# A change to a kernel

A Trainium2 kernel in raw Bass. Each change is traced through the code before it is run; then its result is given, and at the end why.

## The inputs

From the reference program:

~~~python
D_MODEL = 1024
BATCH = 1
SEQ = 512
DEPTH = 2
N_MIXERS = 2
NORM_EPS = 1e-6
MLA_HEADS = 8
MLA_Q_LORA = 384
MLA_KV_LORA = 256
MLA_NOPE = 128
MLA_ROPE = 64
MLA_V = 128
ROPE_THETA = 10000.0
ATTN_QBLOCK = 128
HG_HEADS = 8
HG_DK = D_MODEL // HG_HEADS
HG_DV = D_MODEL // HG_HEADS
HG_CHUNK = 64
PEER_HEADS = 8
PEER_NKEYS = 128
PEER_EXPERTS = PEER_NKEYS * PEER_NKEYS
PEER_QDIM = 256
PEER_HALF = PEER_QDIM // 2
PEER_TOPK = 16
PEER_TBLOCK = 128
kernel_name = 'hybrid_mla_hgrn2_peer'
_drawn_inputs = setup_inputs
def setup_inputs(seed: int = 0) -> dict:
    key = jax.random.key(seed)
    ks = jax.random.split(key, 20)
    n_a = (DEPTH + N_MIXERS - 1) // N_MIXERS
    n_b = DEPTH // N_MIXERS
    F = HG_HEADS * HG_DK
    E = HG_HEADS * HG_DV
    def nrm(k, shape, scale):
        return jax.random.normal(k, shape, jnp.float32) * scale
    def gain(k, shape):
        return 1.0 + 0.02 * jax.random.normal(k, shape, jnp.float32)
    return {
        'x': nrm(ks[0], (BATCH, SEQ, D_MODEL), 1.0),
        'positions': jnp.broadcast_to(jnp.arange(SEQ, dtype=jnp.int32), (BATCH, SEQ)),
        'ln_mix': gain(ks[1], (DEPTH, D_MODEL)),
        'ln_ffn': gain(ks[2], (DEPTH, D_MODEL)),
        'ln_final': gain(ks[3], (D_MODEL,)),
        'mla_w_in': nrm(ks[4], (n_a, D_MODEL, MLA_Q_LORA + MLA_KV_LORA + MLA_ROPE), D_MODEL ** -0.5),
        'mla_q_norm': gain(ks[5], (n_a, MLA_Q_LORA)),
        'mla_w_q_up': nrm(ks[6], (n_a, MLA_Q_LORA, MLA_HEADS * (MLA_NOPE + MLA_ROPE)), MLA_Q_LORA ** -0.5),
        'mla_kv_norm': gain(ks[7], (n_a, MLA_KV_LORA)),
        'mla_w_kv_up': nrm(ks[8], (n_a, MLA_KV_LORA, MLA_HEADS * (MLA_NOPE + MLA_V)), MLA_KV_LORA ** -0.5),
        'mla_w_out': nrm(ks[9], (n_a, MLA_HEADS * MLA_V, D_MODEL), (MLA_HEADS * MLA_V) ** -0.5),
        'hg_w_in': nrm(ks[10], (n_b, D_MODEL, 2 * F + 2 * E), D_MODEL ** -0.5),
        'hg_lb': nrm(ks[11], (DEPTH, F), 0.5),
        'hg_out_norm': gain(ks[12], (n_b, E)),
        'hg_w_out': nrm(ks[13], (n_b, E, D_MODEL), E ** -0.5),
        'peer_w_q': nrm(ks[14], (DEPTH, D_MODEL, PEER_HEADS * PEER_QDIM), D_MODEL ** -0.5),
        'peer_sub_keys': nrm(ks[15], (DEPTH, PEER_HEADS, 2, PEER_NKEYS, PEER_HALF), PEER_HALF ** -0.5),
        'peer_u': nrm(ks[16], (DEPTH, PEER_EXPERTS, D_MODEL), D_MODEL ** -0.5),
        'peer_v': nrm(ks[17], (DEPTH, PEER_EXPERTS, D_MODEL), (PEER_HEADS * PEER_TOPK) ** -0.5),
    }
def setup_inputs(seed=0):
    import zlib
    import numpy as np
    out = dict(_drawn_inputs(seed))
    spreads = {}
    factors = {'ln_mix': 3.158,
     'ln_ffn': 41.147,
     'ln_final': 9.027,
     'mla_q_norm': 8.0,
     'mla_kv_norm': 8.0,
     'hg_out_norm': 18.052}
    for name, (base, spread) in spreads.items():
        noise = np.random.default_rng([zlib.crc32(name.encode()), seed]).standard_normal(out[name].shape)
        drawn = base * np.exp(spread * noise) if base else spread * noise
        out[name] = __import__('jax').numpy.asarray(drawn.astype(out[name].dtype))
    for name, factor in factors.items():
        out[name] = (out[name] * factor).astype(out[name].dtype)
    return out
~~~

## The kernel

This version passes the check below. Parts that the changes do not touch are left out, as marked.

~~~python
from contextlib import ExitStack
import numpy as np
import concourse.bass as bass
from concourse import mybir
ALU = mybir.AluOpType
ACT = mybir.ActivationFunctionType
AX = mybir.AxisListType
F32 = mybir.dt.float32
F32R = mybir.dt.float32r
BF16 = mybir.dt.bfloat16
F16 = mybir.dt.float16
I32 = mybir.dt.int32
U32 = mybir.dt.uint32
P = 128
SEQ, DM = 512, 1024
TT = SEQ // P
KC = DM // P
HEADS = 8
EPS = 1e-6
Q_LORA, KV_LORA, NOPE, ROPE = 384, 256, 128, 64
QC, VC = Q_LORA // P, KV_LORA // P
Q_TILES = HEADS + HEADS * ROPE // P
PARTNER = [lane ^ 16 for lane in range(32)]
ATT_SCALE = float(NOPE + ROPE) ** -0.5
THETA = 10000.0
# ... lines 26 to 31 stand in the diff
SMALLEST_F = 2.0 ** -63
INV_2PI = 1.0 / (2.0 * np.pi)
ROUNDER = 12582912.0
TWO_PI = [6.28125, 0.0019350051879882812]
TWO_PI.append(2.0 * np.pi - TWO_PI[0] - TWO_PI[1])
PI_BELOW = 3.1415925
RING = 4
APART = 2
AFTER_VALUES = (TT - 1, *range(TT - 1))
GF = 4
GG = NKEYS // GF
DENSE_T = TT - 1
D = DENSE_T * P
FAR = TT - 1
QUADS = D // 4
HALF_QUADS = 8
HALF_TOK = 4 * HALF_QUADS
HALVES = QUADS // HALF_QUADS
ROWS = 6
EARLY_ROWS = 4
FIRST_GATHER = 12
FIRST_DVE_LOW = 36
ROUTES_AT = 38
FIRST_QUAD, END_QUAD = 41, 118
FAR_STEPS = NKEYS - 6
STREAM = [("z", 6), ("q_up", 5), ("k_up", 2), ("v_up", 2), ("mla_out", 8),
          ("pq0", 16), ("u0", NKEYS), ("v0", NKEYS),
          ("hg_q", 8), ("hg_f", 8), ("hg_i", 8), ("hg_g", 8), ("hg_out", 8),
          ("pq1", 16), ("u1", NKEYS), ("v1", NKEYS)]
BASE, N_TILES = {}, 0
for _name, _n in STREAM:
    BASE[_name] = N_TILES
    N_TILES += _n
C_ID, C_ONE, C_IOTA, C_CAUSAL, C_INV, C_SGN, C_COLS = 0, 128, 256, 384, 512, 513, 514
G_NAMES = [("mix0", KC), ("ffn0", KC), ("mix1", KC), ("ffn1", KC), ("q", QC), ("kv", VC), ("out", KC),
           ("lb0", KC), ("lb1", KC)]
G_AT, G_COLS = {}, 0
for _name, _n in G_NAMES:
    G_AT[_name] = G_COLS
    G_COLS += _n
ARENA = 26304
M_LEVEL, M_IOTA, M_PAIR, M_COLS = SEQ, SEQ + 8 * P, SEQ + 9 * P, SEQ + 9 * P + 2 * TOPK
GATE_UNIT = 4096.0
def quads_before(tile):
    return QUADS * min(max(tile - FIRST_QUAD, 0), END_QUAD - FIRST_QUAD) // (END_QUAD - FIRST_QUAD)
def dots_before(tile):
    first = FIRST_DVE_LOW - RING + 1
    return HK * min(max(tile - first, 0), NKEYS - first) // (NKEYS - first)
def dots_done_by(count):
    return next(t for t in range(NKEYS) if dots_before(t + 1) >= count)
def low_by_dve(n):
    return any(BASE[f"u{k}"] + FIRST_DVE_LOW <= n < BASE[f"v{k}"] + NKEYS for k in range(2))
def adds_before(step):
    return min(HK * step // FAR_STEPS, HK)
def lows_before(n):
    return sum(not low_by_dve(k) for k in range(n)), sum(low_by_dve(k) for k in range(n))
class Banks:
    def __init__(self):
        self.bank, self.before, self.ready, self.frees = {}, {}, {}, {}
        self.signals = 0
        self.count = {"act": 0, "dve": 0, "exp": 0, "state": 0, "kd": 0, "sum": 0, "spread": 0, "gate": 0}
        self.turn, self.last = {}, {}
    def add(self, key, frees, tile=None, banks=tuple(range(8))):
        n = self.turn.get(banks, 0)
        self.turn[banks] = n + 1
        bank = self.bank[key] = banks[n % len(banks)]
        self.before[key] = self.last.get(bank)
        self.last[bank] = key
        if tile is None:
            self.signals += 1
            self.ready[key] = ("ps_ready", self.signals)
        else:
            self.ready[key] = ("tile_used", tile + 1)
        self.count[frees] += 1
        self.frees[key] = (frees, self.count[frees])
SPREAD_AT = {(5, 6): 0, (6, 3): 1, (6, 6): 2, (7, 3): 3}
ROOTS = [(0, 4), (4, 7), (7, 8)]
def gate_parts(h, p):
    n = 8 * h + p
    return (2, 1, 2, 1, 1, 1, 0, 0)[(n - 4) % 8] if 4 <= n < 8 * HEADS - 4 else 0
def gate_finished(n):
    return n // 8 if n % 8 == 5 else None
def recurrence():
    part = 0
    while part < KC:
        yield "gate", 0, part
        part += 1
    for n in range(8 * HEADS + 2):
        h, p = divmod(n, 8)
        if n < 8 * HEADS:
            if p == 1:
                yield "kd", h, 0
            yield "a", h, p
            if p == 3:
                yield "st", h, 0
            if (h, p) in SPREAD_AT:
                yield "spread", SPREAD_AT[h, p], 0
            for k in range(gate_parts(h, p)):
                yield "gate", part // KC, part % KC
                part += 1
        if n >= 2 and (n - 2) % 8 == 7:
            yield "values", (n - 2) // 8, 0
            yield "ho", (n - 2) // 8, 0
        if n % 8 == 0 and n >= 16:
            yield "hss", n // 8 - 2, 0
    yield "spread", 4, 0
    yield "project", 0, 0
    yield "hss", HEADS - 1, 0
    yield "spread", 5, 0
    yield "spread", 6, 0
    yield "project", 2, 0
    yield "spread", 7, 0
def plan():
    b = Banks()
    def norm(k):
        for c in range(KC):
            b.add(("xT", k, c), "dve")
    def eight(name, last_tile, frees, banks=tuple(range(8))):
        for n in range(8):
            b.add((name, n), frees, last_tile if n == 7 else None, banks)
    norm(0)
    for m in range(6):
        b.add(("z", m), "dve" if m == 5 else "act", BASE["z"] + m)
        if m in (3, 5):
            b.add(("zss", m // 5), "sum")
    for m in range(Q_TILES):
        end = 3 * m + 2
        last = end % 8 == 7 or m == Q_TILES - 1
        b.add(("q_up", m), "act" if m < HEADS else "dve", BASE["q_up"] + end // 8 if last else None)
    for m in range(8):
        end = 2 * m + 1
        b.add(("k_up", m), "act", BASE["k_up"] + end // 8 if end % 8 == 7 else None)
    for n in range(8):
        b.add(("v_up", n), "act", BASE["v_up"] + VC - 1 if n == 7 else None, (3, 4, 5, 6, 7))
        if n == 1:
            for k in range(AHEAD):
                b.add(("s", k), "exp", None, (0, 1, 2, 3))
    for n in range(AHEAD, 4 * HEADS + AHEAD + 1):
        if n < 4 * HEADS:
            b.add(("s", n), "exp", None, (0, 1, 2, 3))
        if AHEAD <= n < 4 * HEADS + AHEAD:
            b.add(("pT", n - AHEAD), "act", None, (4, 5))
        if n > AHEAD and (n - AHEAD) % 4 == 0:
            b.add(("o", (n - AHEAD) // 4 - 1), "dve", None, (6, 7))
    eight("mla_out", BASE["mla_out"] + 7, "dve")
    def peer(layer):
        norm(2 * layer + 1)
        for n in range(17):
            if n < 16:
                b.add((f"pq{layer}", n), "act", BASE[f"pq{layer}"] + n)
            if n >= 1:
                b.add((f"sc{layer}", n - 1), "act")
        for n in range(2 * DENSE_T):
            b.add((f"v{layer}", n), "dve", BASE[f"v{layer}"] + NKEYS - 1 if n == 2 * DENSE_T - 1 else None,
                  (4, 5, 6, 7, 0, 1))
    peer(0)
    norm(2)
    for n in range(8):
        b.add(("hg_q", n), "act", BASE["hg_q"] + n)
    for n in range(8):
        b.add(("hg_f", n), "act", BASE["hg_f"] + n)
    eight("hg_i", BASE["hg_i"] + 7, "act", (2, 3, 6, 0, 1, 4, 5, 7))
    for what, h, p in recurrence():
        if what == "a":
            b.add(("a", h, p), "dve", None, (0, 1))
        elif what == "gate":
            if p == 0:
                b.add(("hg_g", h), "gate", BASE["hg_g"] + h, (6,))
        elif what not in ("values", "project"):
            b.add((what, h), *{"spread": ("spread", None, (4,)), "kd": ("kd", None, (4,)), "st": ("state", None, (5,)),
                               "ho": ("act", None, (7,)), "hss": ("sum", None, (5,))}[what])
    eight("hg_out", BASE["hg_out"] + 7, "dve", (0, 1, 2, 3, 6, 7, 5, 4))
    peer(1)
    return b
def model(nc, x, pos, consts, masks, gains, fgain, frows, mla_t, hg_t, pq_t, keys_t, u_t, u_rows, v_t, out):
    jobs = plan()
    ctx = ExitStack()
    with ctx:
        def sb(name, shape, dt=F32):
            return ctx.enter_context(nc.sbuf_tensor(name, shape, dt))
        sems = {}
        def sem(name):
            if name not in sems:
                sems[name] = ctx.enter_context(nc.semaphore(name))
            return sems[name]
        acts_dram = nc.dram_tensor("acts_dram", [NKEYS, P, D], F32, kind="Internal").ap()
        gates_dram = nc.dram_tensor("gates_dram", [GG, P, HALVES, GF, HALF_TOK], F32, kind="Internal").ap()
        PS = ctx.enter_context(nc.psum_tensor("PS", [P, 8, 512], F32))
        w_raw = sb("w_raw", [P, RING, 1024])
        w_hi = sb("w_hi", [P, RING, 1024], F32R)
        w_lo = sb("w_lo", [P, RING, 1024], F32R)
        x_hi = sb("x_hi", [P, KC, SEQ], F32R)
        x_lo = sb("x_lo", [P, KC, SEQ], F32R)
        resid = sb("resid", [P, TT, DM])
        const = sb("const", [P, C_COLS])
        mask_bits = sb("mask_bits", [P, M_COLS], mybir.dt.uint16)
        mask = mask_bits[:, :].bitcast(BF16)
        gain = sb("gain", [P, G_COLS])
        stat = sb("stat", [P, 16])
        arena = sb("arena", [P, ARENA])
        row_top, row_rec, row_bias, row_sum = (
            [stat[:, AHEAD * n + k:AHEAD * n + k + 1] for k in range(AHEAD)] for n in range(4))
        ident = const[:, C_ID:C_ID + P]
        ones = const[:, C_ONE:C_ONE + P]
        iota = const[:, C_IOTA:C_IOTA + P]
        causal = const[:, C_CAUSAL:C_CAUSAL + P]
        keep = mask[:, 0:SEQ]
        iota_pairs = mask[:, M_IOTA:M_PAIR].rearrange("p (e w) -> p e w", w=2)
        pair16 = mask[:, M_PAIR:M_COLS].rearrange("p (a w) -> p a w", w=2)
        level_mask = [mask[:, SEQ + P * n:SEQ + P * (n + 1)] for n in range(8)]
        def f32(ap):
            return ap.bitcast(F32)
        def cut(offset, *shape):
            n = int(np.prod(shape))
            ap = arena[:, offset:offset + n]
            if len(shape) == 1:
                return ap
            names = "abcd"[:len(shape)]
            return ap.rearrange(f"p ({' '.join(names)}) -> p {' '.join(names)}", **dict(zip(names, shape)))
        zT = cut(0, 5, SEQ)
        cosT, sinT = cut(3584, SEQ), cut(4096, SEQ)
        tmp = cut(4608, 4, SEQ)
        qn, kn = cut(6656, HEADS, SEQ), cut(10752, HEADS, SEQ)
        qr, kr = cut(14848, 4, SEQ), cut(16896, SEQ)
        vtok = cut(17408, TT, DM)
        pT = cut(21504, 2, TT, SEQ)
        prob = cut(0, AHEAD, SEQ)
        posi = tmp[:, 1, :].bitcast(I32)
        scaled = cut(22176, TT, DM)
        act_st = cut(0, RING, D)
# ... lines 262 to 321 left out
        def tile_order(k):
            return AFTER_VALUES if k in (2, 4) else tuple(range(TT))
# ... lines 324 to 332 left out
        def was_freed(eng, key):
            frees, count = jobs.frees[key]
            eng.wait_ge(freed[frees], count)
        def wait_low(eng, n):
            by_pool, by_dve = lows_before(n)
            if low_by_dve(n):
                eng.wait_ge(dve_low, by_dve + 1)
            else:
                eng.wait_ge(pool_low, by_pool + 1)
# ... lines 342 to 366 left out
        def _(sp):
# ... lines 368 to 371 left out
            def load_range(name, count, first=0):
                tiles = blocks[name]
                for k in range(first, first + count):
# ... lines 375 to 383 left out
            def experts(layer):
# ... lines 385 to 387 left out
                was_freed(sp, ("mla_out", 7) if layer == 0 else ("hg_out", 7))
# ... lines 389 to 440 left out
        def _(pool):
            def lows(first, end):
                for n in range(first, end):
# ... lines 444 to 446 left out
            def gather(layer, first, end):
                for k in range(first, end):
# ... lines 449 to 493 left out
        def _(act):
# ... lines 495 to 527 left out
            def norm(k, last_tile=None):
                rstd_of_resid(k)
                if k == 0:
                    for n in range(2):
                        high(n, n, 0)
                    act.wait_ge(sem("gain_in"), 16)
                else:
                    for n in range(last_tile - APART + 1, last_tile + 1):
                        next_high(n)
                for c in range(KC):
                    g = G_AT[["mix0", "ffn0", "mix1", "ffn1"][k]] + c
                    ready(act, ("xT", k, c))
                    act.activation(x_hi[:, c, :], PSb(("xT", k, c)), ACT.Copy,
                                   scale=gain[:, g:g + 1]).then_inc(sem("x_high"), 1)
# ... lines 542 to 544 left out
            norm(0)
# ... lines 546 to 626 left out
            for n in range(8 - APART):
                next_high(BASE["mla_out"] + n)
            def experts(layer):
# ... lines 630 to 633 left out
                norm(2 * layer + 1, bq - 1)
# ... lines 635 to 677 left out
                for s in range(2 * NKEYS):
# ... lines 679 to 685 left out
                    if s < 2 * NKEYS - APART:
# ... lines 687 to 697 left out
            norm(2, BASE["v0"] + NKEYS - 1)
# ... lines 699 to 723 left out
            def decay(h):
                act.wait_ge(sem("cumulated"), h + 1)
                if h >= 2:
                    was_freed(act, ("st", h - 2))
# ... lines 728 to 746 left out
            def roots(b):
                first, last = ROOTS[b]
                was_freed(act, ("hss", last - 1))
                act.activation(root_sq[:, first:last, :], mean_sq[:, first:last, :], ACT.Sqrt)\
# ... lines 751 to 765 left out
            was_freed(act, ("hg_i", 1))
# ... lines 767 to 805 left out
            for n in range(8 - APART):
# ... lines 807 to 810 left out
        def _(dve):
# ... lines 812 to 832 left out
            def norm(k, name=None, scale=scale_rows):
                for i in range(TT + 1):
                    if i == 1 and k in (2, 4):
                        scale(k, 0)
                    if i < TT and (i or k not in (2, 4)):
                        if name is not None:
                            add_to_resid(name, tile_order(k)[i])
                        if i >= 2 or i == 1 and k not in (2, 4):
                            scale(k, i - 1)
                        mean_square(k, i)
                    if i == TT:
                        scale(k, i - 1)
                if scale is not scale_rows:
                    return
                for c in range(KC):
                    g = G_AT[["mix0", "ffn0", "mix1", "ffn1"][k]] + c
                    dve.wait_ge(sem("x_high"), KC * k + c + 1)
                    free(dve.scalar_tensor_tensor(x_lo[:, c, :], PSb(("xT", k, c)), gain[:, g:g + 1],
                                                  f32(x_hi[:, c, :]), ALU.mult, ALU.subtract),
                         ("xT", k, c))
            def add_to_resid(name, t):
# ... lines 854 to 857 left out
                was_freed(dve, (name, 2 * t + 1))
                dve.sem_inc(sem("resid_done"), 1)
            dve.memset(stat[:, 12:13], 1.0).then_inc(sem("one_made"), 1)
            norm(0)
# ... lines 862 to 887 left out
            def latent_mean(n):
# ... lines 889 to 891 left out
                was_freed(dve, ("zss", n))
                dve.sem_inc(sem("latent_mean"), 1)
            def scale_latents(n, ms):
                dve.wait_ge(sem("latent_root"), n + 1)
                chain(dve.reciprocal(tmp[:, n, :], tmp[:, n, :]))
                for m in ms:
                    was_freed(dve, ("z", m))
# ... lines 899 to 916 left out
            was_freed(dve, ("q_up", Q_TILES - 1))
            dve.sem_inc(sem("rotated"), 1)
            def row_max(n):
# ... lines 920 to 922 left out
                if n >= AHEAD:
                    was_freed(dve, ("s", n - AHEAD))
# ... lines 925 to 937 left out
            for n in range(4 * HEADS):
                w = (n % 4 + 1) * P
                was_freed(dve, ("s", n))
# ... lines 941 to 1006 left out
            def experts(layer):
                bu, bv = BASE[f"u{layer}"], BASE[f"v{layer}"]
                norm(2 * layer + 1, "mla_out" if layer == 0 else "hg_out")
                dve.wait_ge(sem("far_gain_in"), 16 * (layer + 1))
                dve.tensor_tensor(far_x, scaled[:, FAR, :], far_gain, ALU.mult).then_inc(sem("far_scaled"), 1)
                for n in range(16):
                    was_freed(dve, (f"sc{layer}", n))
# ... lines 1014 to 1124 left out
            norm(2, "v0")
            out_gain = gain[:, G_AT["out"]:G_AT["out"] + HEADS]
            chain(dve.tensor_scalar(out_gain, out_gain, 0.5, None, ALU.mult))
            for h in range(HEADS):
                was_freed(dve, ("hg_f", h))
# ... lines 1130 to 1154 left out
            def mask_level(n):
# ... lines 1156 to 1164 left out
                was_freed(dve, ("a", h, p - 1))
# ... lines 1166 to 1183 left out
            def gate_head(h):
                was_freed(dve, ("ho", h))
                was_freed(dve, ("hg_g", h))
# ... lines 1187 to 1197 left out
            def head_rstd(b):
                first, last = ROOTS[b]
                dve.wait_ge(sem("head_root"), b + 1)
                dve.reciprocal(rstd[:, first:last, :], root_sq[:, first:last, :]).then_inc(sem("head_rstd"), 1)
            def gated(h):
# ... lines 1203 to 1205 left out
                was_freed(dve, ("spread", h))
# ... lines 1207 to 1211 left out
            for n in range(8 * HEADS):
                h, k = divmod(n, 8)
                scale_level(n)
                if n >= 2:
                    mask_level(n - 2)
                if k == 3 and h >= 2:
                    head_mean(h - 2)
                if gate_finished(n) is not None:
                    gate_silu(gate_finished(n))
                if k == 6:
                    dve.wait_ge(sem("decay"), h + 1)
                    states(h)
                if k == 7:
                    if h >= 1:
                        gate_head(h - 1)
                    dve.wait_ge(sem("level_x"), (h + 1) * LEVELS)
                    dve.tensor_tensor(gq[:, h, :], gq[:, h, :], e_all[:, h % 2, :], ALU.mult)\
                       .then_inc(sem("q_decayed"), 1)
                if (h, k) == (5, 5):
                    head_rstd(0)
                if (h, k) in ((6, 1), (6, 6), (7, 1), (7, 6)):
                    gated({(6, 1): 0, (6, 6): 1, (7, 1): 2, (7, 6): 3}[h, k])
                if (h, k) in ((7, 1), (7, 3), (7, 5)):
                    gated_low(k // 2)
            mask_level(8 * HEADS - 2)
            mask_level(8 * HEADS - 1)
            gated_low(3)
            head_mean(6)
            head_rstd(1)
            gated(4)
            gate_head(7)
            head_mean(7)
            gated(5)
            gated_low(4)
            head_rstd(2)
            gated(6)
            gated_low(5)
            gated(7)
            gated_low(6)
            gated_low(7)
            experts(1)
            dve.wait_ge(sem("product_made"), 2 * NKEYS)
            dve.sem_inc(sem("final_free"), 1)
            def scale_final(k, i):
                t = tile_order(k)[i]
                if i == 0:
                    dve.wait_ge(sem("fgain_in"), 16)
                reciprocal_root(k, i)
                dve.scalar_tensor_tensor(final[:, t, :], resid[:, t, :], stat[:, t:t + 1], final_gain,
                                         ALU.mult, ALU.mult).then_inc(sem("final_made"), 1)
            norm(4, "v1", scale_final)
        @block.tensor
        def _(pe):
            def begin(key):
                if jobs.before[key] is not None:
                    was_freed(pe, jobs.before[key])
            def end(mm, key):
                return mm.then_inc(sem(jobs.ready[key][0]), 1)
            def three(ps, wh, wl, xh, xl, start, stop):
                pe.matmul(ps, wh, xh, start=start, stop=False)
                pe.matmul(ps, wh, xl, start=False, stop=False)
                return pe.matmul(ps, wl, xh, start=False, stop=stop)
            def across(ps, slot, normed=None, first=0, last=KC):
                cols = ps.shape[-1]
                for kc in range(first, last):
                    if normed is not None:
                        was_freed(pe, ("xT", normed, kc))
                    w = slice(kc * P, (kc + 1) * P)
                    mm = three(ps, w_hi[:, slot, w], w_lo[:, slot, w], x_hi[:, kc, 0:cols], x_lo[:, kc, 0:cols],
                               kc == 0, kc == KC - 1)
                return mm
            def projection(name, m, normed=None):
                n = BASE[name] + m
                wait_low(pe, n)
                begin((name, m))
                end(across(PSb((name, m)), n % RING, normed if m == 0 else None), (name, m))
            def half_row(name, kcs, x_at, kc, n):
                slot, xc = (BASE[name] + kc) % RING, x_at + kc
                t, w = slice(n // 2 * P, n // 2 * P + P), slice(n % 2 * 512, n % 2 * 512 + 512)
                if kc == 0:
# ... lines 1292 to 1303 stand in the diff
                        if t == 0:
                            wait_low(pe, BASE[name] + kc)
                            x_wait(kc)
                        for n in (2 * t, 2 * t + 1):
                            mm = half_row(name, kcs, x_at, kc, n)
                            if kc == kcs - 1:
                                end(mm, (name, n))
                        if t == TT - 1 and kc < kcs - 1:
                            mm.then_inc(tile_used, 1)
            def norm(k):
                for i, t in enumerate(tile_order(k)):
                    pe.wait_ge(sem("scaled"), TT * k + i + 1)
                    for c in range(KC):
                        if i == 0:
                            begin(("xT", k, c))
                        mm = pe.transpose(PSb(("xT", k, c))[:, t * P:(t + 1) * P],
                                          scaled[:, t, c * P:(c + 1) * P], ident)
                        if i == TT - 1:
                            end(mm, ("xT", k, c))
            pe.wait_ge(sem("ident_in"), 16)
            norm(0)
            pe.wait_ge(sem("const_in"), 16)
            def sum_of_squares(n, ms):
                begin(("zss", n))
                for m in ms:
                    pe.wait_ge(sem("latent_sq"), m + 1)
                    mm = pe.matmul(PSb(("zss", n)), ones, qn[:, m, :], start=m == ms[0], stop=m == ms[-1])
                end(mm, ("zss", n))
            for k in range(4):
                projection("z", k, 0)
            sum_of_squares(0, range(QC))
            projection("z", 4)
            wait_low(pe, BASE["z"] + 5)
            begin(("z", 5))
            for kc in range(KC):
                mm = across(PSb(("z", 5)), (BASE["z"] + 5) % RING, None, kc, kc + 1)
                if kc < QC + VC:
                    mm.then_inc(sem("latent_room"), 1)
            end(mm, ("z", 5))
            sum_of_squares(1, range(QC, QC + VC))
            def blocks_of(name, count, kcs, x_at):
                for m in range(count):
                    begin((name, m))
                    for kc in range(kcs):
                        b = kcs * m + kc
                        n = BASE[name] + b // 8
                        w = slice(b % 8 * P, b % 8 * P + P)
                        if name == "q_up" and m == 0:
                            pe.wait_ge(sem("latent_low"), kc + 1)
                        if b % 8 == 0:
                            wait_low(pe, n)
                        mm = three(PSb((name, m)), w_hi[:, n % RING, w], w_lo[:, n % RING, w],
                                   x_hi[:, x_at + kc, :], x_lo[:, x_at + kc, :], kc == 0, kc == kcs - 1)
                        if b % 8 == 7 and kc < kcs - 1:
                            mm.then_inc(tile_used, 1)
                    end(mm, (name, m))
            blocks_of("q_up", Q_TILES, QC, 0)
            pe.wait_ge(sem("latent_low"), QC + VC)
            blocks_of("k_up", 8, VC, QC)
            def score(n):
                h, qt = n // 4, n % 4
                w, q, part = (qt + 1) * P, slice(qt * P, qt * P + P), slice(h % 2 * 64, h % 2 * 64 + 64)
                begin(("s", n))
                s = PSb(("s", n))[:, 0:w]
                pe.matmul(s, qn[:, h, q], kn[:, h, 0:w], start=True, stop=False)
                end(pe.matmul(s, qr[part, h // 2, q], kr[part, 0:w], start=False, stop=True), ("s", n))
            for t in range(TT):
                for kc in range(VC):
                    if t == 0:
                        wait_low(pe, BASE["v_up"] + kc)
                    for n in (2 * t, 2 * t + 1):
                        mm = half_row("v_up", VC, QC, kc, n)
                        if kc == VC - 1:
                            end(mm, ("v_up", n))
                    if t == TT - 1 and kc < VC - 1:
                        mm.then_inc(tile_used, 1)
                if t == 0:
                    pe.wait_ge(sem("rotated"), 1)
# ... lines 1382 to 1393 stand in the diff
                        mm = pe.transpose(PSb(("pT", k))[:, j * P:(j + 1) * P],
                                          prob[:, k % AHEAD, j * P:(j + 1) * P], ident)
                    end(mm, ("pT", k))
                if n > AHEAD and (n - AHEAD) % 4 == 0:
                    h = (n - AHEAD) // 4 - 1
# ... lines 1399 to 1410 stand in the diff
                    pe.sem_inc(gates_made, 4)
                norm(2 * layer + 1)
                for n in range(17):
                    if n < 16:
                        key = (f"pq{layer}", n)
                        wait_low(pe, bq + n)
                        begin(key)
                        end(across(PSb(key), (bq + n) % RING, 2 * layer + 1 if n == 0 else None), key)
                    if n >= 1:
                        key = (f"sc{layer}", n - 1)
                        begin(key)
                        if n == 1:
                            pe.wait_ge(sem("keys_in"), 16 * (layer + 1))
                        was_freed(pe, (f"pq{layer}", n - 1))
                        for t in range(TT):
                            mm = pe.matmul(PSb(key)[:, t * P:(t + 1) * P], qT[:, (n - 1) % 2, t * P:(t + 1) * P],
                                           keysT[:, n - 1, :], start=True, stop=True)
                        end(mm, key)
                was_freed(pe, (f"sc{layer}", 15))
                def route_rows():
                    for n in range(3):
                        pe.wait_ge(*((sem("routed"), layer + 1) if n < 2 else (sem("gates"), layer + 1)))
                        for t in range(DENSE_T):
                            src = ids[:, n, t, :] if n < 2 else top[:, t].rearrange("p h k -> p (h k)")
                            mm = pe.transpose(PS[:, 4 + n, t * P:(t + 1) * P], src, ident)
                        mm.then_inc(sem("routeT_ps"), 1)
                def spread(q):
                    pe.wait_ge(sem("routeT"), layer + 1)
                    pe.wait_ge(onehots, QUADS // 2 * layer + q // 2 + 1)
                    pe.wait_ge(gate_moved, QUADS * layer + q + 1)
                    o = q // 2 % 2
                    for k in range(4):
                        for w in range(2):
                            mm = pe.matmul(PS[:, 4 + q % 4, k * P:(k + 1) * P], onehot1[:, o, q % 2 * 4 + k],
                                           onehot2[:, o, w, q % 2 * 4 + k], start=w == 0, stop=w == 1)
                    mm.then_inc(gates_made, 1)
                for c in range(NKEYS):
                    if c == ROUTES_AT:
                        route_rows()
                    for q in range(quads_before(c), quads_before(c + 1)):
                        spread(q)
                    wait_low(pe, bu + c)
                    pe.wait_ge(gelu_done, NKEYS * layer + c + 1)
                    across(PS[:, c % 4, 0:D], (bu + c) % RING).then_inc(tile_used, 1)
                pe.wait_ge(gate_moved, QUADS * (layer + 1) + 4)
                def value_rows(c, n):
                    xh, xl = product_at(x_hi, c), product_at(x_lo, c)
                    key, w = (f"v{layer}", n), slice(n % 2 * 512, n % 2 * 512 + 512)
                    mm = three(PSb(key), xh[:, n // 2], xl[:, n // 2], w_hi[:, (bv + c) % RING, w],
                               w_lo[:, (bv + c) % RING, w], c == 0, c == NKEYS - 1)
                    return end(mm, key) if c == NKEYS - 1 else mm
                for c in range(NKEYS - APART):
                    wait_low(pe, bv + c)
                    pe.wait_ge(sem("product_low"), NKEYS * layer + c + 1)
                    for n in range(2 * DENSE_T):
                        if c == 0 and n == 4:
                            pe.wait_ge(gelu_done, NKEYS * (layer + 1) + 2)
                        mm = value_rows(c, n)
                    mm.then_inc(tile_used, 1)
                for t in range(DENSE_T):
                    for c in range(NKEYS - APART, NKEYS):
                        if t == 0:
                            wait_low(pe, bv + c)
                            pe.wait_ge(sem("product_low"), NKEYS * layer + c + 1)
                        for n in (2 * t, 2 * t + 1):
                            mm = value_rows(c, n)
                        if t == DENSE_T - 1 and c < NKEYS - 1:
                            mm.then_inc(tile_used, 1)
                pe.wait_ge(gelu_done, NKEYS * (layer + 1) + 4)
            experts(0)
            norm(2)
            for name in ("hg_q", "hg_f"):
                for m in range(8):
                    projection(name, m, 2 if name == "hg_q" else None)
            token_major("hg_i", 8, 0, lambda kc: None, APART)
            def upper(ap, p):
                return ap.rearrange("p (b s m) -> p b s m", s=2, m=P >> p)[:, :, 1]
            for what, h, p in recurrence():
                if what == "kd":
                    begin(("kd", h))
# ... lines 1491 to 1510 left out
                elif what == "st":
                    begin(("st", h))
                    if h == 0:
                        was_freed(pe, ("hg_i", 7))
                    was_freed(pe, ("kd", h))
# ... lines 1516 to 1545 left out
                elif what == "project":
                    for kc in (h, h + 1):
                        wait_low(pe, BASE["hg_out"] + kc)
                        pe.wait_ge(sem("gated_low"), kc + 1)
                        for n in range(4):
                            half_row("hg_out", 8, 0, kc, n)
                elif what == "values":
                    begin(("ho", h))
                    was_freed(pe, ("a", h, LEVELS))
# ... lines 1555 to 1559 left out
                else:
                    was_freed(pe, ("st", h))
# ... lines 1562 to 1567 left out
            for kc in range(4):
                for n in range(4, 8):
                    mm = half_row("hg_out", 8, 0, kc, n)
                mm.then_inc(tile_used, 1)
            token_major("hg_out", 8, 0, lambda kc: pe.wait_ge(sem("gated_low"), kc + 1), APART, 4)
# ... lines 1573 to 1646 left out
~~~

## The check

Each version is built for the chip and then run in the instruction-level simulator with its race detector on. The run must end, and the outputs must be finite and agree with the reference within bounds. A version can fail by a data race, a semaphore race, a deadlock, NaN or inf, wrong values, a read of memory that it has not written, or a refusal by the build. The simulator fills memory that was never written with NaN and refuses most reads of bytes that still belong to an earlier tile.

## Change 1, to the kernel above

~~~diff
--- before.py
+++ after.py
@@ -26,6 +26,7 @@
 NKEYS, TOPK = 128, 16
 HK = HEADS * TOPK
 AHEAD = 3
+OUT_EARLY = [(0, 0), (0, 1), (1, 0), (1, 1), (0, 2), (0, 3)]
 LEVELS = 7
 STAIRS = 8 * TOPK + 8
 LOWEST = -3.0e38
@@ -1292,12 +1293,13 @@
                     begin((name, n))
                 return three(PSb((name, n)), x_hi[:, xc, t], x_lo[:, xc, t], w_hi[:, slot, w],
                              w_lo[:, slot, w], kc == 0, kc == kcs - 1)
-            def token_major(name, kcs, x_at, x_wait, apart=1, first=0):
+            def token_major(name, kcs, x_at, x_wait, apart=1, first=0, early=()):
                 for kc in range(first, kcs - apart):
                     wait_low(pe, BASE[name] + kc)
                     x_wait(kc)
                     for n in range(8):
-                        mm = half_row(name, kcs, x_at, kc, n)
+                        if (kc, n) not in early:
+                            mm = half_row(name, kcs, x_at, kc, n)
                     mm.then_inc(tile_used, 1)
                 for t in range(TT):
                     for kc in range(kcs - apart, kcs):
@@ -1382,12 +1384,19 @@
                     was_freed(pe, ("k_up", 7))
                     for n in range(AHEAD):
                         score(n)
+            def out_rows(parts):
+                for kc, n in parts:
+                    wait_low(pe, BASE["mla_out"] + kc)
+                    was_freed(pe, ("o", kc))
+                    half_row("mla_out", 8, 0, kc, n)
             for n in range(AHEAD, 4 * HEADS + AHEAD + 1):
                 if n < 4 * HEADS:
                     score(n)
                 if AHEAD <= n < 4 * HEADS + AHEAD:
                     k = n - AHEAD
                     h, qt = k // 4, k % 4
+                    if k == 4 * HEADS - 1:
+                        out_rows([(kc, n) for kc in range(2) for n in range(2)])
                     pe.wait_ge(sem("prob"), k + 1)
                     begin(("pT", k))
                     for j in range(qt + 1):
@@ -1399,12 +1408,14 @@
                     begin(("o", h))
                     if h == 0:
                         was_freed(pe, ("v_up", 7))
+                    if h == HEADS - 1:
+                        out_rows([(0, 2), (0, 3)])
                     was_freed(pe, ("pT", 4 * h + 3))
                     for j in range(TT):
                         mm = pe.matmul(PSb(("o", h))[:, j * P:SEQ], vtok[:, j, h * P:(h + 1) * P],
                                        pT[:, h % 2, j, j * P:SEQ], start=j == 0, stop=j == TT - 1)
                     end(mm, ("o", h))
-            token_major("mla_out", 8, 0, lambda kc: was_freed(pe, ("o", kc)), APART)
+            token_major("mla_out", 8, 0, lambda kc: was_freed(pe, ("o", kc)), APART, 0, OUT_EARLY)
             def experts(layer):
                 bu, bv, bq = BASE[f"u{layer}"], BASE[f"v{layer}"], BASE[f"pq{layer}"]
                 if layer == 0:
~~~

### Trace

1. The diff, hunk by hunk.
 - Hunk 1 adds the constant `OUT_EARLY`, six (kc, n) pairs.
 - Hunk 2 gives `token_major` an `early` argument. Pairs in it are skipped in the first loop, and `tile_used` is still raised once per kc.
 - Hunk 3 defines `out_rows` on the PE queue and calls it at `k == 4 * HEADS - 1` (k = 31) with (0,0), (0,1), (1,0), (1,1). It waits on the weight lows and on `("o", kc)`, then issues `half_row`, which writes the PSUM banks of `("mla_out", n)`.
 - Hunk 4 calls `out_rows([(0, 2), (0, 3)])` after `begin(("o", 7))` and before the matmuls of `("o", 7)`. It also passes `OUT_EARLY` to the later `token_major`.
 - `plan()` and `Banks` are not altered.

2. Do the skipped pairs match the early ones? The early calls make (0,0), (0,1), (1,0), (1,1), (0,2), (0,3), the same six as `OUT_EARLY`. In `token_major` with `apart` 2, kc runs 0 to 5 in the first loop. At kc = 0, n 0 to 3 are skipped and n = 4 to 7 run. At kc = 1, n 0 and 1 are skipped and 2 to 7 run. `mm` is bound in both trips, so `mm.then_inc(tile_used, 1)` lands on n = 7 of each. The `tile_used` count is unchanged. Each group n starts with kc = 0 (`start` is `kc == 0`) and adds kc = 1 later, so the accumulation order is kept. This closes.

3. Weight side: `wait_low(pe, BASE["mla_out"] + kc)` for kc 0 and 1. Could these lows depend on a later event? With RING = 4, tiles 0 and 1 of mla_out reuse the slots of tiles four earlier, which are k_up's two tiles. `blocks_of("k_up", 8, VC, QC)` ends both long before k = 31. The highs come from ACT. The printed `for n in range(8 - APART): next_high(BASE["mla_out"] + n)` is six calls for an eight-tile block, but the body of `next_high` is left out. This question stays open and is not needed if a printed wait decides.

4. Data side: `was_freed(pe, ("o", kc))` for kc 0 and 1. `("o", 0)` is issued in the trip n = 7 (AHEAD 3, n − 3 = 4), and `("o", 1)` at n = 11. Both are before k = 31, which is trip n = 34. DVE can free them without further PE work, so these waits can be met.

5. Banks: which does `("mla_out", n)` get? `add` picks `banks[n % len(banks)]`, with `turn` kept per tuple. Uses of the default tuple before mla_out:
 - `norm(0)` adds 8.
 - z adds 6, and zss adds 2 (m = 3 and 5), giving 16.
 - q_up adds Q_TILES = 8 + 8·64//128 = 12, giving 28.
 - k_up adds 8, giving 36.
 - v_up uses (3,4,5,6,7), s uses (0,1,2,3), pT uses (4,5) and o uses (6,7). These are other tuples with their own turns.
 So `("mla_out", 0)` takes 36 % 8 = bank 4. Groups 1, 2 and 3 take banks 5, 6 and 7, and groups 4 to 7 take banks 0 to 3.

6. Predecessors: `before` is the last key planned on that bank. pT k takes `(4, 5)[k % 2]`, so pT 30 is in bank 4 and pT 31 is in bank 5. o h takes `(6, 7)[h % 2]`, so o 6 is in bank 6 and o 7 is in bank 7. All are planned before `eight("mla_out", ...)`. Therefore `before` is:
 - mla_out 0: pT 30
 - mla_out 1: pT 31
 - mla_out 2: o 6
 - mla_out 3: o 7

7. Does the early `half_row` carry out the bank wait? The printed lines are `if kc == 0:` and then `begin((name, n))`. `begin` does `was_freed(pe, jobs.before[key])`, so every early pair with kc = 0 waits.

8. Walk of the first call, trip n = 34, k = 31, n not below 32 so no score is issued.
 - (0,0): `begin` waits for pT 30 to be freed. Its transposes were issued at trip n = 33, so ACT can copy and free them. The wait is met.
 - (0,1): `begin` waits for pT 31 to be freed. Its transposes `pe.transpose(PSb(("pT", k))...` and `end(mm, ("pT", k))` for k = 31 stand after this call, in the same trip of the same PE program.
 
9. Could that wait be met some other way? `frees[("pT", 31)]` is ("act", N), where N counts the frees="act" jobs up to pT 31. Every job planned earlier under "act" (z, q_up, k_up, v_up, pT 0 to 30) gives at most N − 1. Jobs planned after it that use "act" begin with pq0, which needs PE work after this point. ACT's copy of pT 31 waits for the ready signal that `end` raises, and PE has not reached it. PE waits on ACT and ACT waits on PE. The wait sits in the PE instruction stream, so nothing behind it is issued. The Trainium skill names an unsatisfiable set of dependencies or semaphore waits as a kernel-level cause of hangs, and this is such a case.

10. Might the reorder of PE help? The Trainium skill says that TensorE's queue pulls only weight loads ahead, and that matmuls start and complete in program order. A transpose is a matmul with its mode on, so pT 31 cannot overtake the wait.

11. Second call, in trip n = 35. (0,2) waits on o 6, which is already issued, and this closes. (0,3) waits on o 7, while the matmuls of `("o", 7)` come after `out_rows([(0, 2), (0, 3)])`. That is a second wait of PE on its own later work, with the same end. It would be met only if the first were passed.

12. Other classes: the operands of `half_row` are the same forms as before, and the PSUM groups are in distinct banks 4 to 7. `begin` orders them against earlier users, so no bank race precedes the stop. No buffer is added, so space does not change.

13. Weighing: the wait of `begin(("mla_out", 1))` for pT 31 is reached first and is certain on every schedule, because it depends only on the printed plan and PE program order. The wait on o 7 is a second one of the same kind. The open point of step 3 could only add another stall. The forecast is a deadlock in the last attention trips, on the tensor queue.

Verdict before the run: it deadlocks (chance of passing: 3 in 100).

### Result

The version deadlocked.

~~~text
DeadlockException: Deadlock detected!
simulate(): machine quiescent with 32 timeline(s) still parked — deadlock:
  core 0 I-103: parked on SemWait { wait: SyncWait { sync_type: semaphore, id: 111, ant_name: Some("pool_low"), wait_mode: sem_ge_imm, wait_value: Some(20), wait_reg: None }, receive_overhead_ns: 0 }
  core 0 I-10736: parked on SemWait { wait: SyncWait { sync_type: semaphore, id: 179, ant_name: Some("o_high"), wait_mode: sem_ge_imm, wait_value: Some(8), wait_reg: None }, receive_overhead_ns: 7 }
  core 0 I-18104: parked on SemWait { wait: SyncWait { sync_type: semaphore, id: 102, ant_name: Some("act_freed"), wait_mode: sem_ge_imm, wait_value: Some(61), wait_reg: None }, receive_overhead_ns: 29 }
[cut]
~~~

## Trying a fix

Steps 8 and 9 found this fault: `act_freed` at 61 in the third line is pT 31's count (5 + 8 + 8 + 8 + 32). Step 11's wait on o 7 is the same slip. A repair must give groups 0 to 3 the score banks. The message is cut.

~~~diff
--- before.py
+++ after.py
@@ -175,5 +175,5 @@
         if n > AHEAD and (n - AHEAD) % 4 == 0:
             b.add(("o", (n - AHEAD) // 4 - 1), "dve", None, (6, 7))
-    eight("mla_out", BASE["mla_out"] + 7, "dve")
+    eight("mla_out", BASE["mla_out"] + 7, "dve", (0, 1, 2, 3, 5, 4, 6, 7))
     def peer(layer):
         norm(2 * layer + 1)
~~~

The new tuple starts its own turn, so groups 0 to 3 follow s 28 to s 31, whose exps need no later PE work. The default turn falls from 44 to 36, the same modulo 8, so later banks stay. The pair (5, 4) is descending, as in `hg_out`, which `add_to_resid` already serves. The remaining risk is the left-out code that makes the weights of tile 1 early; two tiles are likely ready. Chance of passing: 88 in 100.

The patched version passed the check.

The run confirms that the patched plan lets both early calls through; it was not run on a chip. The patch cures the fault and keeps all six early pairs, and only bank choices, with the bank waits that follow from them, move. "A repair must give groups 0 to 3 the score banks" is too strong: group 0's wait on pT 30 and group 2's wait on o 6 could already be met. The remarks on the exps of s 28 to s 31, on tile 1's weights and on `add_to_resid` serving a descending pair rest on left-out lines.

## Why change 1 failed

A wait in the PE program on a PSUM bank's last user, where PE also makes that user, can be met only if that user's producing instructions stand earlier in the PE program. `before`, set in `plan()`, names that user, and the planned order of the jobs says nothing of where PE issues its early rows. Before the change `token_major` ran after the whole loop, which had issued pT 31 and o 7.

A chip would hang too (not run): the Trainium skill lists unsatisfiable semaphore waits as a cause.

The trace in hindsight. The forecast was right. Steps 6 to 9 decided it: pT 31 in bank 5, and a wait on it placed before its transposes.

Step 3 rested on left-out lines (`next_high`). A stop at (0, 1) comes after `wait_low` for kc = 0, so that wait was met; the run of the patched version settles kc = 1 as well.

The second fault, in step 11, is real in the code: (0, 3) waits on o 7 before its matmuls. The failing run stopped before it. The patched version does not have it, because group 3 now sits in bank 3, after s 31.

To carry over. When work is issued earlier on the queue that also makes the bank's previous user, look up which job last held each bank and confirm that this job's producing instructions, and whatever else its freeing needs from that queue, already stand before the new wait.
